# A change to a kernel

A Trainium2 kernel in raw Bass. Each change is traced through the code before it is run; then its result is given, and at the end why.

## The inputs

From the reference program:

~~~python
D_MODEL = 1024
BATCH = 1
SEQ = 512
DEPTH = 2
GDN_HEADS = 4
GDN_DK = 128
GDN_DV = 128
GDN_CHUNK = 64
CONV_K = 4
MLA_HEADS = 8
MLA_Q_LORA = 384
MLA_KV_LORA = 256
MLA_NOPE = 128
MLA_ROPE = 64
MLA_DV = 128
ROPE_THETA = 10000.0
Q_BLOCK = 128
LRU_WIDTH = 512
LRU_BLOCKS = 8
LRU_BW = LRU_WIDTH // LRU_BLOCKS
RG_C = 8.0
RMS_EPS = 1e-6
L2_EPS = 1e-6
GDN_WIDTH = GDN_HEADS * GDN_DV
MLA_WIDTH = MLA_HEADS * MLA_DV
MIX_WIDTH = GDN_WIDTH + MLA_WIDTH + LRU_WIDTH
MLA_QK = MLA_NOPE + MLA_ROPE
IN_SPLITS = (GDN_HEADS * GDN_DK, GDN_HEADS * GDN_DK, GDN_WIDTH, GDN_HEADS, GDN_HEADS, GDN_WIDTH,
             MLA_Q_LORA, MLA_KV_LORA, MLA_ROPE, MLA_WIDTH,
             LRU_WIDTH, LRU_WIDTH)
IN_WIDTH = sum(IN_SPLITS)
DEPTH_2 = 1
GRID_W = 64
CTX_LEN = 256
HEAD_DIM = 64
A_HEADS = 4
R_HEADS = 4
R_DK = 64
R_DV = 128
A_QK = A_HEADS * 2 * HEAD_DIM
A_V = A_HEADS * 2 * HEAD_DIM
R_QK = R_HEADS * R_DK
R_V = R_HEADS * R_DV
D_IN = 2 * A_QK + A_V + 2 * R_QK + 2 * R_V
def setup_inputs(seed=0):
    out = dict(first_inputs(seed))
    for name, value in second_inputs(seed + 1).items():
        if name != "x":
            out[name + "_2"] = value
    return out
def setup_inputs(seed=0):
    import zlib
    import numpy as np
    out = dict(_drawn_inputs(seed))
    spreads = {}
    factors = {'gdn_out_norm': 3.857,
     'mla_q_norm': 8.0,
     'mla_kv_norm': 8.0,
     'lru_b_r': 26.781,
     'lru_b_i': 20.252,
     'lambda_q2_2': 3.178,
     'lambda_k2_2': 8.0,
     'ret_norm_g_2': 3.54,
     'dattn_norm_g_2': 2.95}
    for name, (base, spread) in spreads.items():
        noise = np.random.default_rng([zlib.crc32(name.encode()), seed]).standard_normal(out[name].shape)
        drawn = base * np.exp(spread * noise) if base else spread * noise
        out[name] = __import__('jax').numpy.asarray(drawn.astype(out[name].dtype))
    for name, factor in factors.items():
        out[name] = (out[name] * factor).astype(out[name].dtype)
    return out
~~~

## The kernel

This version passes the check below. Parts that the changes do not touch are left out, as marked.

~~~python
import math
from contextlib import ExitStack
import numpy as np
import concourse.bass as bass
from concourse import mybir
P = 128
S = 512
D = 1024
KD = D // P
L = 2
CH = S // P
GH = 4
MH = 8
QL, KVL = 3, 2
LW = 4
NMIX = 16
# ... lines 17 to 27 left out
K0, Q0, V0, GZ0, LX0, LZ0, MQ0, MKV0, MKR, MZ0, NPROJ = 0, 4, 8, 12, 16, 20, 24, 27, 29, 30, 38
UQ0, UK0, UV0, NSTREAM = 38, 50, 58, 66
# ... lines 30 to 34 left out
K_ID, K_TRI, K_BIG, K_BIGT, K_PERM, K_COS, K_SIN, K_ONE, K_EPS, K_MHALF, NCONST = (
    0, 128, 256, 384, 512, 640, 1152, 1664, 1665, 1666, 1666 + 16)
def slots_of(plan):
    at, n = {}, 0
    for st in plan:
        if st[0] == "ada":
            at[st] = n
            n += 1
        elif st[0] == "proj":
            i = st[1]
            if i < UQ0:
                at[st] = n
                n += 1
            else:
                group, first = (2, UQ0) if i < UK0 else (4, UK0) if i < UV0 else (CH, UV0)
                if (i - first) % group == 0:
                    n += 1
                at[st] = n - 1
    return at, n
def layer_plan():
    rest = iter(range(NPROJ))
    plan = [("norm",), ("gates",), ("ada", 0)]
    def fill(n=1):
        plan.extend(("proj", next(rest)) for _ in range(n))
    fill(2)
    plan.append(("decay",))
    fill(2)
    plan.append(("l2sum", 0))
    fill()
    plan.append(("l2row", 0))
    fill(3)
    plan.append(("l2sum", 1))
    fill()
    plan.append(("l2row", 1))
    fill(4)
    for c in range(CH):
        plan.append(("prep", c))
        fill()
        plan.append(("first", c))
    for li in range(1, LEVELS + 1):
        plan += [("u", li, 0), ("u", li, 1)]
        fill()
        plan += [("x", li, 0), ("x", li, 1)]
    plan += [("wn", c) for c in range(CH)]
    for c in range(CH):
        plan.append(("value", c))
        fill()
        plan.append(("state", c))
        fill()
        plan.append(("gdnout", c))
    plan.append(("latsum",))
    plan.append(("lrugate", 0))
    plan.append(("lrugate", 1))
    fill()
    plan += [("latrow",), ("lrugate", 2), ("lrugate", 3)]
    plan += [("proj", i) for i in rest]
    spread, ada = [], iter(range(1, ADA_LAYER))
    for n, st in enumerate(plan):
        spread.append(st)
        if n >= 3 and st[0] in ("proj", "l2sum", "l2row", "prep", "decay") and not ("u", 1, 0) in spread:
            t = next(ada, None)
            if t is not None:
                spread.append(("ada", t))
# ... lines 98 to 105 stand in the diff
        plan.append(("proj", t))
        if t - UK0 < 4:
            plan.append(("rope", t - UK0))
    return plan
PLAN = layer_plan()
SLOT_AT, SLOT_OUT = slots_of(PLAN)
NSLOT = SLOT_OUT + 2 * KD
# ... lines 113 to 117 left out
def first_block(nc, stream, cols, gates_w, lru_w, mk, bf, xT, CST, cond, mod):
    ctx = ExitStack()
    with ctx:
        def sb(name, shape, dt=F32):
            return ctx.enter_context(nc.sbuf_tensor(name, shape, dt))
        def sem(name):
            return ctx.enter_context(nc.semaphore(name))
        bank = [ctx.enter_context(nc.psum_tensor(f"bank{i}", [P, 512], F32)) for i in range(8)]
        bank4 = [b[:].rearrange("p (h t) -> p h t", h=4) for b in bank]
        hT = sb("hT", [P, KD, S])
        mixed = sb("mixed", [P, NMIX, S])
# ... lines 129 to 133 left out
        wlru = sb("wlru", [P, LW, 2, P])
        arena = sb("arena", [P, 21 * 1024])
        lruu = sb("lruu", [P, LW, S])
# ... lines 137 to 148 left out
        lr = part(12, 4).rearrange("p (j t) -> p j t", j=LW)
        li_ = part(16, 4).rearrange("p (j t) -> p j t", j=LW)
        la = part(20, 4).rearrange("p (j t) -> p j t", j=LW)
        lm = part(24, 4).rearrange("p (j t) -> p j t", j=LW)
# ... lines 153 to 170 left out
        cpar, npar = small(456, 4), small(460, 4)
# ... lines 172 to 179 left out
        ident = CST[:, K_ID:K_ID + P]
# ... lines 181 to 183 left out
        s = {n: sem(n) for n in (
            "small_in squared norm_sum norm_sqrt norm_rec norm_row h_ready gates_mm soft_v soft_a "
            "decay_mm decay_v decay_a proj_mm conv_step silu_done evict_a square_done l2_sum l2_sqrt l2_rec "
            "l2_row l2_done prep_mm prep_v first_mm inv_v u_mm u_sb x_mm wn_mm wn_sb vn_mm vn_sb state_mm "
            "state_v osq_a osum_v opow_p on_v ot_mm gdn_done ada_mm ada_v lat_sq lat_sum lat_sqrt lat_rec lat_row lat_done "
            "lru_mm lru_sig lru_a lru_v rope_mm rope_v s_mm max_v exp_a soft2_v t_mm pt_v pt_a pv_mm mla_done out_mm x_done "
# ... lines 190 to 192 left out
        def proj_emptied(eng, i):
            if i < NPROJ and on_dve(i):
                eng.wait_ge(s["conv_step"], 4 * (count_before(i, True) + 1))
            elif i < GZ0:
                raise AssertionError
            else:
                eng.wait_ge(s["evict_a"], i - count_before(min(i, NPROJ), True) + 1)
# ... lines 200 to 204 left out
        ROPE_AT = {a[0]: n for n, a in enumerate([st[1:] for st in PLAN if st[0] == "rope"])}
        def rope_src(j):
            return MKR if j == 4 else UQ0 + 8 + j
        def evict_n(i):
            return i - count_before(min(i, NPROJ), True) + 1
# ... lines 210 to 216 left out
        with nc.Fori(0, L) as layer:
            with nc.Block() as block:
# ... lines 219 to 235 left out
                def _(pe):
# ... lines 237 to 245 left out
                    def row_of(dst, colv):
                        return mm(dst, colv.to_broadcast([P, P]), ident, start=True, stop=True)
# ... lines 248 to 266 left out
                    def proj(i):
# ... lines 268 to 277 left out
                        elif i < UK0:
                            t = i - UQ0
# ... lines 280 to 287 left out
                        elif i < UV0:
# ... lines 289 to 307 left out
                        if used:
                            owed.append(i)
                    def ada(t):
# ... lines 311 to 319 left out
                        owed.append(t)
# ... lines 321 to 328 left out
                    def l2sum(g):
# ... lines 330 to 333 left out
                        for h in range(GH):
                            for c in range(CH):
                                o = 32 + g * 16 + c * 4 + h
                                last = mm(bank[2][:, o:o + 1], mixed[:, 4 + 4 * g + h, c * P:(c + 1) * P], one,
# ... lines 338 to 350 left out
                    def prep(c):
# ... lines 352 to 363 left out
                        for h in range(GH):
                            last = nc.tensor.transpose(bank4[4][:, h, :], kT[:, c, h, :], ident)
                        last.then_inc(s["prep_mm"], 1)
                        for h in range(GH):
                            last = nc.tensor.transpose(bank4[5][:, h, :], vT[:, c, h, :], ident)
                        last.then_inc(s["prep_mm"], 1)
                    def first(c):
# ... lines 371 to 373 left out
                        for h in range(GH):
                            last = nc.tensor.transpose(bank4[6][:, h, :], nA[:, c, h, :], ident)
# ... lines 376 to 412 left out
                    def value(c):
# ... lines 414 to 422 left out
                    def state(c):
# ... lines 424 to 435 left out
                    def gdnout(c):
# ... lines 437 to 439 left out
                        for h in range(GH):
                            last = nc.tensor.transpose(bank4[7][:, h, :], on[:, h, :], ident)
                        last.then_inc(s["ot_mm"], 1)
                    def latsum():
# ... lines 444 to 449 left out
                        last.then_inc(s["lat_sum"], 1)
                    def latrow():
# ... lines 452 to 457 left out
                    def lrugate(j):
# ... lines 459 to 461 left out
                        else:
                            pe.wait_ge(s["lru_sig"], 2 * j)
                        for g in range(2):
                            mm(bank[3 + g][:], wlru[:, j, g, :], lruu[:, j, :], start=True, stop=True).then_inc(s["lru_mm"], 1)
                    def rope(j):
                        pe.wait_ge(s["evict_a"], evict_n(rope_src(j)))
# ... lines 468 to 473 left out
                    def scores(n):
# ... lines 475 to 477 left out
                        if n == 0:
                            pe.wait_ge(s["evict_a"], evict_n(NSTREAM - 1))
                            pe.wait_ge(s["rope_v"], 15)
                            pe.wait_ge(s["lru_sig"], 8)
# ... lines 482 to 488 left out
                    def turn(n):
# ... lines 490 to 493 left out
                        for k in range(q + 1):
                            last = nc.tensor.transpose(bank4[4 + n % 2][:, k, :], Pr[:, n % 3, k * P:(k + 1) * P], ident)
# ... lines 496 to 506 left out
                    def out(o):
                        if o >= 2:
                            pe.wait_ge(s["x_done"], o - 1)
                        if o == 0:
                            pe.wait_ge(s["mla_done"], MH)
                            pe.wait_ge(s["gdn_done"], CH)
                            pe.wait_ge(s["lru_v"], 24)
                        for half in range(2):
                            w = slot(SLOT_OUT + 2 * o + half)
                            for k in range(8):
                                last = mm(bank[o % 2][:], w[:, k * P:(k + 1) * P], mixed[:, half * 8 + k, :],
# ... lines 518 to 521 left out
                            owed.append(o)
                    do = {"norm": norm, "gates": gates, "proj": proj, "decay": decay, "l2sum": l2sum, "l2row": l2row,
                          "ada": ada, "prep": prep, "first": first, "u": u, "x": x_, "wn": wn, "value": value, "state": state,
                          "gdnout": gdnout, "latsum": latsum, "latrow": latrow, "lrugate": lrugate, "rope": rope}
# ... lines 526 to 538 left out
                def _(act):
                    af = nc.scalar.activation
                    def norm():
                        for k in range(KD):
# ... lines 543 to 547 left out
                            af(hT[:, k, :], xT[:, k, :], ACT.Square).then_inc(s["squared"], 1)
                        act.wait_ge(s["norm_sqrt"], 1)
                        af(hs, hs, ACT.Sqrt, bias=epsc, scale=1.0 / D).then_inc(s["norm_sqrt"], 1)
                    def gates():
                        act.wait_ge(s["soft_v"], 1)
                        gb = bank[7][:, 64:96].rearrange("p (c n) -> p c n", c=CH)
                        af(eb.rearrange("p (c n) -> p c n", c=CH), gb[:, :, 0:4], ACT.Exp, scale=-1.0).then_inc(s["soft_a"], 1)
                        af(ealog, col[:, C_ALOG:C_ALOG + 4], ACT.Exp).then_inc(s["soft_a"], 1)
                        act.wait_ge(s["soft_v"], 3)
                        af(e1, az, ACT.Exp, scale=-1.0).then_inc(s["soft_a"], 1)
                        act.wait_ge(s["soft_v"], 4)
                        af(ln1, w1, ACT.Ln).then_inc(s["soft_a"], 1)
                    def decay():
                        for c in range(CH):
                            act.wait_ge(s["decay_mm"], 2 + c)
                            af(X[:, c], bank4[3 + c], ACT.Exp).then_inc(s["decay_a"], 1)
                        act.wait_ge(s["decay_v"], 6)
                        af(egl, gl, ACT.Exp).then_inc(s["decay_a"], 1)
                        af(egc, gcc, ACT.Exp).then_inc(s["decay_a"], 1)
                        af(ekd, kdx, ACT.Exp).then_inc(s["decay_a"], 1)
                        for c in range(CH):
# ... lines 569 to 571 left out
                            af(nA[:, c], nA[:, c], ACT.Exp, scale=-1.0).then_inc(s["decay_a"], 1)
                            af(at[:, c], at[:, c], ACT.Exp).then_inc(s["decay_a"], 1)
                    def proj(i):
                        b = bank[i % 2]
                        if i < GZ0:
# ... lines 577 to 580 left out
                            if i < V0:
                                act.wait_ge(s["silu_done"], i + 1)
                                af(mixed[:, 4 + i, :].rearrange("p (c t) -> p c t", c=CH), dst, ACT.Square
# ... lines 584 to 588 left out
                        if GZ0 <= i < LX0:
                            af(mixed[:, i - GZ0, :], b[:], ACT.Silu).then_inc(s["evict_a"], 1)
                        elif LZ0 <= i < MQ0:
                            af(mixed[:, 12 + i - LZ0, :], b[:], ACT.Silu).then_inc(s["evict_a"], 1)
                        elif MQ0 <= i < MKR:
                            af(lat[:, i - MQ0, :], b[:], ACT.Copy).then_inc(s["evict_a"], 1)
                        elif i == MKR:
                            af(kpe[:], b[:], ACT.Copy).then_inc(s["evict_a"], 1)
                        elif i < NPROJ:
                            if i == MZ0:
                                act.wait_ge(s["l2_sum"], 2)
                            af(mixed[:, 4 + i - MZ0, :], b[:], ACT.Silu).then_inc(s["evict_a"], 1)
                        else:
                            if i == UQ0:
                                act.wait_ge(s["lru_v"], 24)
                                act.wait_ge(s["lat_sum"], 1)
                            if i < UQ0 + 8:
                                dst = qn[:, i - UQ0, :]
                            elif i < UK0:
                                dst = qpe[:, i - UQ0 - 8, :]
                            elif i < UV0:
                                dst = kn[:, i - UK0, :]
                            else:
                                half, c = divmod(i - UV0, CH)
                                dst = vtok[:, c, half * 512:(half + 1) * 512]
                            af(dst, b[:], ACT.Copy).then_inc(s["evict_a"], 1)
                    def l2sum(g):
                        act.wait_ge(s["l2_sum"], g + 1)
                        af(nrm[:, g * 16:g * 16 + 16], bank[2][:, 32 + g * 16:48 + g * 16], ACT.Sqrt, bias=epsc
# ... lines 618 to 628 left out
                    def value(c):
# ... lines 630 to 633 left out
                    def state(c):
# ... lines 635 to 640 left out
                    def latsum():
                        for k in range(QL + KVL):
                            act.wait_ge(s["evict_a"], evict_n(MQ0 + k))
# ... lines 644 to 646 left out
                        act.wait_ge(s["lat_sqrt"], 2)
                        af(ls, ls, ACT.Sqrt, bias=epsc).then_inc(s["lat_sqrt"], 1)
                    def lrugate(j):
                        for g in range(2):
                            act.wait_ge(s["lru_mm"], 2 * j + g + 1)
                            cb = (C_BR, C_BI)[g] + j
                            if j == 0 and g == 0:
# ... lines 654 to 670 stand in the diff
                    sc = float((128 + 64) ** -0.5)
                    for n in range(len(ATT) + 2):
                        if n < len(ATT):
                            h, q = ATT[n]
                            nk = (q + 1) * P
                            act.wait_ge(s["max_v"], 2 * (n + 1))
                            if n >= 3:
                                act.wait_ge(s["t_mm"], n - 2)
                            af(Pr[:, n % 3, 0:nk], bank[2 + n % 2][:, 0:nk], ACT.Exp, bias=mx[:, n % 4:n % 4 + 1], scale=sc,
# ... lines 680 to 688 left out
                def _(dve):
                    v = nc.vector
                    n_of = {}
                    def step(name, ins, wait=False):
                        n_of[name] = n_of.get(name, 0) + 1
                        ins.then_inc(s[name], 1)
                        if wait:
                            dve.wait_ge(s[name], n_of[name])
                    def norm():
                        for k in range(0, KD, 2):
# ... lines 699 to 702 left out
                            v.tensor_tensor(hT[:, k, :], xT[:, k, :], xT[:, k, :], ALU.mult).then_inc(s["squared"], 1)
# ... lines 704 to 709 left out
                        for k in range(KD):
                            v.scalar_tensor_tensor(hT[:, k, :], xT[:, k, :], col[:, C_GAIN + k:C_GAIN + k + 1], bank[2][:],
                                                   ALU.mult, ALU.mult).then_inc(s["h_ready"], 1)
                    def gates():
# ... lines 714 to 733 left out
                        step("soft_v", v.tensor_scalar(cpar, sp[:, 16:20], -8.0, None, ALU.mult))
                        step("soft_v", v.tensor_scalar(npar, sp[:, 16:20], 8.0, None, ALU.mult))
# ... lines 736 to 755 left out
                    def proj(i):
# ... lines 757 to 767 left out
                        else:
                            j = i - LX0
                            dst = lruu[:, j, :]
# ... lines 771 to 795 left out
                    def prep(c):
# ... lines 797 to 810 left out
                        idb = ident.unsqueeze(1).to_broadcast([P, GH, P])
# ... lines 812 to 819 left out
                    def x_(li, pair):
# ... lines 821 to 827 left out
                        dve.wait_ge(s["inv_v"], n_of["inv_v"])
# ... lines 829 to 832 left out
                    def state(c):
# ... lines 834 to 836 left out
                        if c < CH - 1:
# ... lines 838 to 845 left out
                            dve.wait_ge(s["state_v"], n_of["state_v"])
# ... lines 847 to 850 left out
                    def gdnout(c):
                        dve.wait_ge(s["ot_mm"], c + 1)
                        if c == 0:
                            dve.wait_ge(s["evict_a"], evict_n(LX0 - 1))
                        m4 = mixed[:, 0:4, c * P:(c + 1) * P]
                        v.scalar_tensor_tensor(m4, bank4[7], col[:, C_ON:C_ON + 1], m4, ALU.mult, ALU.mult
                                               ).then_inc(s["gdn_done"], 1)
                    def latsum():
                        dve.wait_ge(s["lat_sum"], 1)
                        b = bank[5][:, 0:20].rearrange("p (k c) -> p c k", c=CH)
                        v.tensor_reduce(ls[:, 0:4], b[:, :, 0:3], AX, ALU.add).then_inc(s["lat_sum"], 1)
                        v.tensor_reduce(ls[:, 4:8], b[:, :, 3:5], AX, ALU.add).then_inc(s["lat_sum"], 1)
                        dve.wait_ge(s["lat_sum"], 3)
                        v.tensor_scalar(ls[:, 0:4], ls[:, 0:4], 1.0 / (QL * P), None, ALU.mult).then_inc(s["lat_sqrt"], 1)
                        v.tensor_scalar(ls[:, 4:8], ls[:, 4:8], 1.0 / (KVL * P), None, ALU.mult).then_inc(s["lat_sqrt"], 1)
                        dve.wait_ge(s["lat_sqrt"], 3)
                        v.reciprocal(lrr, ls).then_inc(s["lat_rec"], 1)
                    def latrow():
                        for k in range(QL + KVL):
                            g = k // QL
                            dve.wait_ge(s["lat_row"], g + 1)
# ... lines 872 to 892 stand in the diff
                        step("rope_v", v.tensor_tensor(t, t, CST[:, K_COS:K_COS + S], ALU.mult))
                        step("rope_v", v.tensor_tensor(ropet[:, 0, :], bank[7][:], CST[:, K_SIN:K_SIN + S], ALU.mult), True)
# ... lines 895 to 901 stand in the diff
                    sc = float((128 + 64) ** -0.5)
                    for n in range(len(ATT) + 3):
                        if n < len(ATT):
                            h, q = ATT[n]
                            nk = (q + 1) * P
                            dve.wait_ge(s["s_mm"], n + 1)
                            mc = mx[:, n % 4:n % 4 + 1]
# ... lines 909 to 926 left out
                        if n >= 3 and ATT[n - 3][1] == 3:
                            h = ATT[n - 3][0]
                            dve.wait_ge(s["pv_mm"], h + 1)
                            if h == 0:
                                dve.wait_ge(s["evict_a"], evict_n(NPROJ - 1))
                            v.tensor_tensor(mixed[:, 4 + h, :], mixed[:, 4 + h, :], bank[6 + h % 2][:], ALU.mult
                                            ).then_inc(s["mla_done"], 1)
                    for o in range(KD):
                        dve.wait_ge(s["out_mm"], 2 * (o + 1))
                        v.tensor_tensor(xT[:, o, :], xT[:, o, :], bank[o % 2][:], ALU.add).then_inc(s["x_done"], 1)
# ... lines 937 to 953 left out
AH = 4
# ... lines 955 to 960 left out
EW2 = 2 * D
# ... lines 962 to 972 left out
def proj2_units():
    units = []
    for slot in range(DK0, DV0):
        units.append((slot, NC_, S))
        if slot < DQ0 or RK0 <= slot < RQ0:
            units.append((slot, 0, NC_))
    return units
UNITS = proj2_units()
def norm_helpers(nc, s, bank, epsc, one, ident, hs, hr, width):
    mm = nc.tensor.matmul
    def pe_part(pe, n, sq, chunks, row):
# ... lines 984 to 989 left out
        for c in range(chunks):
            last = mm(bank[row][:, c * P:(c + 1) * P], hr[:, c:c + 1].to_broadcast([P, P]), ident, start=True, stop=True)
        last.then_inc(s["norm_row"], 1)
    def act_part(act, n, src, sq, chunks):
# ... lines 994 to 997 left out
        nc.scalar.activation(hs[:, 0:chunks], hs[:, 0:chunks], ACT.Sqrt, bias=epsc, scale=1.0 / width
# ... lines 999 to 1011 left out
def second_mixer(nc, stream2, ctx_in, cols2, const2, xT, CST, mod, hT, h2rows):
    ctx = ExitStack()
    with ctx:
        def sb(name, shape, dt=F32):
            return ctx.enter_context(nc.sbuf_tensor(name, shape, dt))
        def sem(name):
            return ctx.enter_context(nc.semaphore(name))
        ps = ctx.enter_context(nc.psum_tensor("ps2", [P, 8, 512], F32))
        bank = [ps[:, i, :] for i in range(8)]
        bank4 = [b.rearrange("p (h t) -> p h t", h=4) for b in bank]
        h2T = hT[:, :, NC_:NT]
        mixed = sb("mixed2", [P, 2 * AH, S])
# ... lines 1024 to 1057 left out
        ident = CST[:, K_ID:K_ID + P]
# ... lines 1059 to 1061 left out
        s = {n: sem("b_" + n) for n in (
            "small_in ctx_in squared norm_sum norm_sqrt norm_rec norm_row x_ready mods h_scaled h_ready soft_v soft_a "
            "table_v table_a fc_v proj_mm evict_a evict_v dv_mm rope_mm rope_v s_mm max_v exp_a mix_v t_mm at_a pv_mm "
# ... lines 1065 to 1067 left out
        pe_norm, act_norm, dve_norm = norm_helpers(nc, s, bank, epsc, one, ident, hs, hr, D)
        XT = lambda k: xT[:, k, :]
# ... lines 1070 to 1080 left out
        def rope_unit(n):
            kind, t = ROPES[n]
            slot = {"k": DK0, "q": DQ0, "rk": RK0, "rq": RQ0}[kind] + t
            return next(u for u, (sl, a, _) in enumerate(UNITS) if sl == slot and a == NC_)
        UP = len(UNITS)
        DVU, RVU = UP, UP + KT
        def rope(pe, n):
# ... lines 1088 to 1092 left out
        def wait_evicted(eng, u):
            eng.wait_ge(s["evict_a"], u + 1)
# ... lines 1095 to 1099 left out
        with nc.Block() as block:
            @block.sync
            def _(sp_):
# ... lines 1103 to 1114 left out
                for c in range(CH):
                    sp_.wait_ge(s["turn_v"], c + 1)
                    sp_.wait_ge(s["turn_a"], c + 1)
                    sp_.dma_start(h2rows[c * P:(c + 1) * P, :], mixed[:, 2 * c:2 * c + 2, :].rearrange("p a n -> p (a n)")
# ... lines 1119 to 1121 left out
            def _(pe):
# ... lines 1123 to 1135 left out
                for u, (sl, a, n) in enumerate(UNITS):
# ... lines 1137 to 1145 left out
                    if u + 1 == UP or UNITS[u + 1][0] != sl:
                        held.append(sl)
                    for n_r in range(len(ROPES)):
                        if rope_unit(n_r) == u - 1:
                            rope(pe, n_r)
                for n_r in range(len(ROPES)):
                    if rope_unit(n_r) >= UP - 1:
                        rope(pe, n_r)
# ... lines 1154 to 1231 left out
                for h in range(2 * AH):
# ... lines 1233 to 1236 left out
                    for c in range(CH):
                        last = mm(bank[2 + h % 2][:, c * P:(c + 1) * P], rnn[:, 4 * h + c:4 * h + c + 1].to_broadcast([P, P]),
                                  ident, start=True, stop=True)
# ... lines 1240 to 1263 left out
            def _(act):
# ... lines 1265 to 1277 left out
                af(e1, az, ACT.Exp, scale=-1.0).then_inc(s["soft_a"], 1)
# ... lines 1279 to 1281 left out
                af(lamp, lamp, ACT.Exp).then_inc(s["soft_a"], 1)
                def evict(u):
# ... lines 1284 to 1286 left out
                    if sl < DQ0:
                        af(dk[:, sl - DK0, a:a + n], src, ACT.Copy).then_inc(s["evict_a"], 1)
                    elif sl < RK0:
                        af(dq[:, sl - DQ0, :], src, ACT.Copy).then_inc(s["evict_a"], 1)
                    elif sl < RQ0:
                        af(rk[:, sl - RK0, a:a + n], src, ACT.Copy).then_inc(s["evict_a"], 1)
                    elif sl < RG0:
                        af(rq[:, sl - RQ0, :], src, ACT.Copy).then_inc(s["evict_a"], 1)
                    else:
                        af(mixed[:, AH + sl - RG0, :], src, ACT.Silu).then_inc(s["evict_a"], 1)
                for u in range(UP):
                    evict(u)
                for h in range(AH):
                    for d in range(2):
                        i = 2 * h + d
                        act.wait_ge(s["table_v"], 3 * h + d + 1)
                        af(tmp[:, d, :], tmp[:, d, :], ACT.Exp).then_inc(s["table_a"], 1)
                    act.wait_ge(s["table_v"], 3 * (h + 1))
                    for d in range(2):
                        af((tmp[:, 0, 0:FC], tmp[:, 1, 0:FC])[d], dist[:, (Z_CF, Z_CB)[d] - ZO:(Z_CF, Z_CB)[d] - ZO + FC],
                           ACT.Exp, scale=lg[:, 4 * d + h:4 * d + h + 1]).then_inc(s["table_a"], 1)
# ... lines 1308 to 1330 left out
                af(ssn, bank[7][:, 0:32], ACT.Sqrt, bias=epsc, scale=1.0 / P).then_inc(s["hsum_a"], 1)
# ... lines 1332 to 1335 left out
                for c in range(CH):
                    act.wait_ge(s["turn_mm"], 2 * c + 2)
                    af(mixed[:, 2 * c + 1, :], bank[3], ACT.Copy).then_inc(s["turn_a"], 1)
            @block.vector
            def _(dve):
                v = nc.vector
                n_of = {}
                def step(name, ins, wait=False):
                    n_of[name] = n_of.get(name, 0) + 1
                    ins.then_inc(s[name], 1)
                    if wait:
                        dve.wait_ge(s[name], n_of[name])
# ... lines 1348 to 1445 left out
                for h in range(2 * AH):
                    dve.wait_ge(s["hrow_mm"], h + 1)
                    if h < AH:
                        step("head_v", v.scalar_tensor_tensor(mixed[:, h, :], mixed[:, h, :], dn, bank[2 + h % 2], ALU.mult,
                                                              ALU.mult))
                    else:
                        step("head_v", v.scalar_tensor_tensor(dq[:, h - AH, :], dq[:, h - AH, :], col[:, B_RN:B_RN + 1],
                                                              bank[2 + h % 2], ALU.mult, ALU.mult), True)
                        step("head_v", v.tensor_tensor(mixed[:, h, :], mixed[:, h, :], dq[:, h - AH, :], ALU.mult))
                for o in range(KD):
                    dve.wait_ge(s["out_mm"], o + 1)
                    step("x_done", v.scalar_tensor_tensor(xT[:, o, :], bank[o % 2], mod[:, 16 + o, 0:1], xT[:, o, :], ALU.mult,
# ... lines 1458 to 1462 left out
                for c in range(CH):
                    dve.wait_ge(s["turn_mm"], 2 * c + 1)
                    step("turn_v", v.tensor_copy(mixed[:, 2 * c, :], bank[2]))
# ... lines 1466 to 1472 left out
def experts(nc, stream2, route, router_w, cols2, up_w, down_w, xT, CST, mod, hT, h2rows, rows, out):
    ctx = ExitStack()
    with ctx:
        def sb(name, shape, dt=F32):
            return ctx.enter_context(nc.sbuf_tensor(name, shape, dt))
        def sem(name):
            return ctx.enter_context(nc.semaphore("c_" + name))
        ps = ctx.enter_context(nc.psum_tensor("ps3", [P, 8, 512], F32))
        bank = [ps[:, i, :] for i in range(8)]
        bank4 = [b.rearrange("p (h t) -> p h t", h=4) for b in bank]
# ... lines 1483 to 1512 left out
        xb = sb("xb", [P, UN, D])
# ... lines 1514 to 1517 left out
        y = sb("y", [P, 2, D])
        gs = y[:, 1, :].rearrange("p (t n) -> p t n", t=2)
        hs, hr = sb("hs3", [P, 4]), sb("hr3", [P, 4])
        ident = CST[:, K_ID:K_ID + P]
# ... lines 1522 to 1524 left out
        s = {n: sem(n) for n in (
            "cpy_v may_gather may_scatter small_in shared_in logit_mm sig_a route_v pos_mm row_mm shup_mm shsil_a shg_v shdn_mm shx_v xb_v "
            "cur_v hot_v info_mm idx_v xt_mm xt_a xt_v up_mm sil_a g_v gt_mm gt_a dn_mm y_a y_v "
            "acc_mm accx_v squared norm_sum norm_sqrt norm_rec norm_row fin_v out_done").split()}
# ... lines 1529 to 1534 left out
        def yt(c):
            return weights[:].rearrange("p a n -> p (a n)")[:, (c % 3) * TOPK * D:(c % 3 + 1) * TOPK * D]
        pe_norm, act_norm, dve_norm = norm_helpers(nc, s, bank, epsc, one, ident, hs, hr, D)
        XT = lambda k: xT[:, k, :]
# ... lines 1539 to 1542 left out
        with nc.Block() as block:
            @block.sync
            def _(sp):
# ... lines 1546 to 1568 left out
                for c in range(CH):
                    if c >= 3:
                        sp.wait_ge(s["acc_mm"], KD * (c - 2))
                    sp.dma_start(yt(c), rows[c * P * TOPK:(c + 1) * P * TOPK, :].rearrange("(p k) n -> p (k n)", k=TOPK)
# ... lines 1573 to 1581 left out
            def _(pe):
# ... lines 1583 to 1603 left out
                for o in range(KD):
# ... lines 1605 to 1608 left out
                    if o == 1:
                        pe.wait_ge(s["route_v"], N_EXPERT)
                        mm(bank[0][0:1, 0:P], ej[:], ident, start=True, stop=True).then_inc(s["row_mm"], 1)
# ... lines 1612 to 1623 left out
                def turn(i, u):
# ... lines 1625 to 1628 left out
                    for k in range(KD):
                        last = nc.tensor.transpose(bank4[1 + k // 4][:, k % 4, :], xb[:, u % UN, k * P:(k + 1) * P], ident)
# ... lines 1631 to 1643 left out
                def turn_g(i, u):
# ... lines 1645 to 1648 left out
                    for k in range(2):
                        last = nc.tensor.transpose(bank4[5][:, k, :], g[:, b, k * P:(k + 1) * P], ident)
                    last.then_inc(s["gt_mm"], 1)
                def down(i, u):
# ... lines 1653 to 1658 left out
                    for half in range(2):
                        for k in range(2):
                            last = mm(bank[6 + half], gT[:, b, k, :], wdn[:, u % UN, k * D + half * 512:k * D + half * 512 + 512],
# ... lines 1662 to 1683 left out
                up(last_i, UN - 1)
                turn_g(last_i, UN - 2)
                down(last_i, UN - 2)
                turn_g(last_i, UN - 1)
                down(last_i, UN - 1)
                for c in range(CH):
                    pe.wait_ge(rows_in[c], 16)
# ... lines 1691 to 1701 stand in the diff
            @block.scalar
            def _(act):
                af = nc.scalar.activation
                act.wait_ge(s["logit_mm"], 1)
                af(scores[:].rearrange("p c e -> p (c e)"), bank[0][:, 0:CH * NE], ACT.Sigmoid).then_inc(s["sig_a"], 1)
                for t in range(2):
                    act.wait_ge(s["shup_mm"], t + 1)
# ... lines 1709 to 1786 left out
            def _(dve):
                v = nc.vector
                n_of = {}
                def step(name, ins, wait=False):
                    n_of[name] = n_of.get(name, 0) + 1
                    ins.then_inc(s[name], 1)
                    if wait:
                        dve.wait_ge(s[name], n_of[name])
# ... lines 1795 to 1828 left out
                assert n_of["route_v"] == N_MASK, n_of["route_v"]
# ... lines 1830 to 1851 left out
                assert n_of["route_v"] == N_EXPERT, n_of["route_v"]
# ... lines 1853 to 1865 left out
                assert n_of["route_v"] == N_ROUTE, n_of["route_v"]
                for o in range(KD):
                    dve.wait_ge(s["shdn_mm"], o + 1)
                    step("shx_v", v.scalar_tensor_tensor(xT[:, o, :], bank[5 + o % 2], mod[:, 40 + o, 0:1], xT[:, o, :],
# ... lines 1870 to 1932 left out
                blocks(0, (1, 2))
                with dve.Fori(0, last_i) as i:
                    blocks(i, LOOP)
                gate(last_i, UN - 1)
                yev(last_i, UN - 2)
                yev(last_i, UN - 1)
                for c in range(CH):
# ... lines 1940 to 1946 stand in the diff
                for k in range(KD):
                    step("fin_v", v.scalar_tensor_tensor(h2T[:, k, :], XT(k), fn[:, k:k + 1], bank[3], ALU.mult, ALU.mult))
        nc.all_engine_barrier()
def tiled(w, cols):
    part = w[:, cols]
    n = part.shape[0] // P
    return np.ascontiguousarray(part.reshape(n, P, -1).transpose(1, 0, 2)).reshape(P, -1)
def span(a, n=P):
    return list(range(a, a + n))
def first_stream(i, l):
# ... lines 1957 to 1961 left out
    slots.append(tiled(w_in, span(at["mkr"], 64) * 2))
# ... lines 1963 to 1965 left out
    for t in range(6):
        slots.append(np.concatenate([uq[2 * t], uq[2 * t + 1], np.zeros((P, SLOT - 768), w_uq.dtype)], axis=1))
    uk = [tiled(w_ukv, span(256 * h)) for h in range(8)]
    slots += [np.concatenate(uk[4 * t:4 * t + 4], axis=1) for t in range(2)]
    for half in range(2):
        slots.append(tiled(w_ukv, sum((span(256 * (4 * half + h) + 128) for h in range(4)), [])))
    for o in range(8):
        for half in range(2):
            slots.append(tiled(w_out[1024 * half:1024 * half + 1024], span(P * o)))
    ada = [tiled(i["ada_w_2"][0], span(P * t)) for t in range(l * ADA_LAYER, (l + 1) * ADA_LAYER)]
    own = iter(slots)
    ordered = []
    for st in PLAN:
        if st[0] == "ada":
            ordered.append(ada[st[1]])
        elif st[0] == "proj" and SLOT_AT[st] == len(ordered):
            ordered.append(next(own))
# ... lines 1983 to 1995 left out
def lru_blocks(i, l):
    out = np.zeros((P, LW, 2, P), np.float32)
    for g, name in enumerate(("lru_w_r", "lru_w_i")):
        w = i[name][l]
        for j in range(LW):
# ... lines 2001 to 2058 left out
def expert_weights(i):
    w1, w3, w2 = (i[n][0] for n in ("exp_w1_2", "exp_w3_2", "exp_w2_2"))
    up = np.concatenate([w1, w3], axis=2).reshape(NE, KD, P, 2 * DE).transpose(0, 2, 1, 3).reshape(NE, P, EW)
    down = w2.reshape(NE, 2, P, D).transpose(0, 2, 1, 3).reshape(NE, P, EW2)
# ... lines 2063 to 2102 left out
def build(nc, x, ctx_in, cond_in, stream, cols, gates_w, lru_w, const, masks, stream2, cols2, const2, route, router_w,
          up_w, down_w, out):
    h2rows = nc.dram_tensor("h2rows", [S, D], F32, kind="Internal").ap()
    rows = nc.dram_tensor("expert_rows", [S * TOPK, D], F32, kind="Internal").ap()
    with ExitStack() as outer:
        xT = outer.enter_context(nc.sbuf_tensor("xT", [P, KD, S], F32))
        CST = outer.enter_context(nc.sbuf_tensor("CST", [P, NCONST], F32))
        mod = outer.enter_context(nc.sbuf_tensor("mod", [P, NADA, 2], F32))
        start_in = outer.enter_context(nc.semaphore("start_in"))
        with ExitStack() as first:
# ... lines 2113 to 2118 left out
            with nc.Block() as block:
                @block.sync
                def _(sp):
                    sp.dma_start(cond_raw[:].rearrange("p k n -> p (k n)"), cond_in).then_inc(start_in, 16)
                    sp.dma_start(xT[:].rearrange("p k n -> p (k n)"), x).then_inc(start_in, 16)
# ... lines 2124 to 2137 left out
            first_block(nc, stream, cols, gates_w, lru_w, mk, bf, xT, CST, cond, mod)
        hT = outer.enter_context(nc.sbuf_tensor("hT2", [P, KD, NT], F32))
        second_mixer(nc, stream2, ctx_in, cols2, const2, xT, CST, mod, hT, h2rows)
        experts(nc, stream2, route, router_w, cols2, up_w, down_w, xT, CST, mod, hT, h2rows, rows, out)
def by_channels(a):
    return np.ascontiguousarray(a.T.reshape(KD, P, -1).transpose(1, 0, 2)).reshape(P, -1)
def kernel(**inputs):
    import concourse.bacc as bacc
    from concourse.bass_utils import run_bass_kernel_spmd
    i = {name: np.asarray(value) for name, value in inputs.items()}
# ... lines 2148 to 2173 left out
    return np.ascontiguousarray(got.reshape(P, KD, S).transpose(2, 1, 0).reshape(1, S, D))
~~~

## The check

Each version is built for the chip and then run in the instruction-level simulator with its race detector on. The run must end, and the outputs must be finite and agree with the reference within bounds. A version can fail by a data race, a semaphore race, a deadlock, NaN or inf, wrong values, a read of memory that it has not written, or a refusal by the build. The simulator fills memory that was never written with NaN and refuses most reads of bytes that still belong to an earlier tile.

## Change 1, to the kernel above

~~~diff
--- before.py
+++ after.py
@@ -98,8 +98,9 @@
     assert next(ada, None) is None
     spread.insert(spread.index(("u", 1, 0)), ("adaout",))
     plan = spread
-    plan.append(("lruscan",))
+    scan = iter([("lrudecay", j) for j in range(LW)] + [("lruscan", j) for j in range(LW)])
     for t in range(UQ0, UQ0 + 12):
+        plan += [st for st in (next(scan, None),) if st]
         plan.append(("proj", t))
     plan.append(("rope", 4))
     for t in range(UK0, NSTREAM):
@@ -654,17 +655,16 @@
                                 act.wait_ge(s["state_mm"], 7)
                             af((lr, li_)[g][:, j, :], bank[3 + g][:], ACT.Sigmoid, bias=col[:, cb:cb + 1]
                                ).then_inc(s["lru_sig"], 1)
-                    def lruscan():
-                        for j in range(LW):
-                            act.wait_ge(s["lru_sig"], 2 * j + 1)
-                            af(la[:, j, :], lr[:, j, :], ACT.Exp, scale=cpar[:, j:j + 1]).then_inc(s["lru_a"], 1)
-                            act.wait_ge(s["lru_sig"], 8)
-                            af(lr[:, j, :], lr[:, j, :], ACT.Tanh, scale=npar[:, j:j + 1]).then_inc(s["lru_a"], 1)
-                        for j in range(LW):
-                            act.wait_ge(s["lru_v"], 3 * (j + 1))
-                            af(lm[:, j, :], lm[:, j, :], ACT.Sqrt).then_inc(s["lru_a"], 1)
+                    def lrudecay(j):
+                        act.wait_ge(s["lru_sig"], 2 * j + 1)
+                        af(la[:, j, :], lr[:, j, :], ACT.Exp, scale=cpar[:, j:j + 1]).then_inc(s["lru_a"], 1)
+                        act.wait_ge(s["lru_sig"], 8)
+                        af(lr[:, j, :], lr[:, j, :], ACT.Tanh, scale=npar[:, j:j + 1]).then_inc(s["lru_a"], 1)
+                    def lruscan(j):
+                        act.wait_ge(s["lru_v"], 3 * (j + 1))
+                        af(lm[:, j, :], lm[:, j, :], ACT.Sqrt).then_inc(s["lru_a"], 1)
                     do = {"norm": norm, "gates": gates, "proj": proj, "decay": decay, "l2sum": l2sum, "u": u, "wn": wn,
-                          "value": value, "state": state, "latsum": latsum, "lrugate": lrugate, "lruscan": lruscan}
+                          "value": value, "state": state, "latsum": latsum, "lrugate": lrugate, "lrudecay": lrudecay, "lruscan": lruscan}
                     for name, *args in PLAN:
                         if name in do:
                             do[name](*args)
@@ -872,21 +872,19 @@
                             c = C_QN + k if g == 0 else C_KVN + k - QL
                             v.scalar_tensor_tensor(lat[:, k, :], lat[:, k, :], col[:, c:c + 1], bank[6 + g][:], ALU.mult,
                                                    ALU.mult).then_inc(s["lat_done"], 1)
-                    def lruscan():
-                        for j in range(LW):
-                            dve.wait_ge(s["lru_a"], 2 * j + 2)
-                            step("lru_v", v.tensor_tensor(lm[:, j, :], la[:, j, :], la[:, j, :], ALU.mult), True)
-                            step("lru_v", v.scalar_tensor_tensor(lm[:, j, :], lm[:, j, :], 1.0, lr[:, j, :], ALU.add, ALU.mult))
-                            step("lru_v", v.tensor_tensor(li_[:, j, :], li_[:, j, :], lruu[:, j, :], ALU.mult), True)
-                        for j in range(LW):
-                            dve.wait_ge(s["lru_a"], 8 + j + 1)
-                            step("lru_v", v.tensor_tensor(li_[:, j, :], li_[:, j, :], lm[:, j, :], ALU.mult), True)
-                            step("lru_v", v.tensor_tensor_scan(lruu[:, j, :], la[:, j, :], li_[:, j, :], 0.0, ALU.mult,
-                                                               ALU.add), True)
-                            if j == 0:
-                                dve.wait_ge(s["evict_a"], evict_n(MQ0 - 1))
-                            step("lru_v", v.tensor_tensor(mixed[:, 12 + j, :], mixed[:, 12 + j, :], lruu[:, j, :], ALU.mult))
-                        dve.wait_ge(s["lru_v"], n_of["lru_v"])
+                    def lrudecay(j):
+                        dve.wait_ge(s["lru_a"], 2 * j + 2)
+                        step("lru_v", v.tensor_tensor(lm[:, j, :], la[:, j, :], la[:, j, :], ALU.mult), True)
+                        step("lru_v", v.scalar_tensor_tensor(lm[:, j, :], lm[:, j, :], 1.0, lr[:, j, :], ALU.add, ALU.mult))
+                        step("lru_v", v.tensor_tensor(li_[:, j, :], li_[:, j, :], lruu[:, j, :], ALU.mult), True)
+                    def lruscan(j):
+                        dve.wait_ge(s["lru_a"], 8 + j + 1)
+                        step("lru_v", v.tensor_tensor(li_[:, j, :], li_[:, j, :], lm[:, j, :], ALU.mult), True)
+                        step("lru_v", v.tensor_tensor_scan(lruu[:, j, :], la[:, j, :], li_[:, j, :], 0.0, ALU.mult,
+                                                           ALU.add), True)
+                        if j == 0:
+                            dve.wait_ge(s["evict_a"], evict_n(MQ0 - 1))
+                        step("lru_v", v.tensor_tensor(mixed[:, 12 + j, :], mixed[:, 12 + j, :], lruu[:, j, :], ALU.mult), True)
                     def rope(j):
                         t = kpe[:] if j == 4 else qpe[:, j, :]
                         dve.wait_ge(s["rope_mm"], ROPE_AT[j] + 1)
@@ -895,7 +893,7 @@
                         step("rope_v", v.tensor_tensor(t, t, ropet[:, 0, :], ALU.add), True)
                     do = {"norm": norm, "gates": gates, "proj": proj, "decay": decay, "l2sum": l2sum, "l2row": l2row,
                           "adaout": adaout, "prep": prep, "first": first, "x": x_, "state": state, "gdnout": gdnout, "latsum": latsum,
-                          "latrow": latrow, "lruscan": lruscan, "rope": rope}
+                          "latrow": latrow, "lrudecay": lrudecay, "lruscan": lruscan, "rope": rope}
                     for name, *args in PLAN:
                         if name in do:
                             do[name](*args)
@@ -1691,11 +1689,11 @@
                     if c == 0:
                         pe.wait_ge(s["xt_a"], n * UN)
                         pe.wait_ge(s["xt_v"], n * UN)
-                    else:
-                        pe.wait_ge(s["accx_v"], KD * c)
+                    elif c >= 2:
+                        pe.wait_ge(s["accx_v"], KD * (c - 1))
                     for k in range(KD):
                         for m in range(TOPK):
-                            last = mm(bank4[1 + k // 4][:, k % 4, :], yt(c)[:, m * D + k * P:m * D + (k + 1) * P], ident,
+                            last = mm(bank4[1 + 4 * (c % 2) + k // 4][:, k % 4, :], yt(c)[:, m * D + k * P:m * D + (k + 1) * P], ident,
                                       start=(m == 0), stop=(m == TOPK - 1))
                         last.then_inc(s["acc_mm"], 1)
                 pe_norm(pe, 0, XS, CH, 3)
@@ -1940,7 +1938,7 @@
                     for k in range(KD):
                         if k % 4 == 0:
                             dve.wait_ge(s["acc_mm"], KD * c + k + 4)
-                        step("accx_v", v.scalar_tensor_tensor(xT[:, k, c * P:(c + 1) * P], bank4[1 + k // 4][:, k % 4, :],
+                        step("accx_v", v.scalar_tensor_tensor(xT[:, k, c * P:(c + 1) * P], bank4[1 + 4 * (c % 2) + k // 4][:, k % 4, :],
                                                               mod[:, 40 + k, 0:1], xT[:, k, c * P:(c + 1) * P], ALU.mult,
                                                               ALU.add), c == CH - 1 and k == KD - 1)
                 dve_norm(dve, 0, XT, XS, CH)
~~~

### Trace

1. The diff, in order.
 - Hunk 1 (`layer_plan`): the single `("lruscan",)` becomes eight entries, `lrudecay` 0..3 and `lruscan` 0..3, one placed before each of the first eight projections from `UQ0`=38.
 - Hunk 2 (ACT): `lruscan()` is split into `lrudecay(j)` (Exp to `la`, Tanh in `lr`, two `lru_a`) and `lruscan(j)` (Sqrt in `lm`, one `lru_a`). The dictionary is extended.
 - Hunk 3 (DVE): the same split. Each half makes three `lru_v` steps. The last multiply now waits for itself, and the closing `lru_v` wait goes.
 - Hunk 4 (DVE dictionary): adds `lrudecay`.
 - Hunk 5 (PE, experts): accumulation banks become `1 + 4 * (c % 2) + k // 4`. The wait becomes `accx_v >= KD * (c - 1)` from c=2.
 - Hunk 6 (DVE, experts): reads the same new banks.

2. The new plan tail. The iterator has 4+4=8 items and the loop has 12 trips, so `next(scan, None)` gives None for t=46..49. The order is: `lrudecay 0`, `proj 38`, `lrudecay 1`, `proj 39`, `lrudecay 2`, `proj 40`, `lrudecay 3`, `proj 41`, `lruscan 0`, `proj 42`, `lruscan 1`, `proj 43`, `lruscan 2`, `proj 44`, `lruscan 3`, `proj 45`, then `proj 46` to `proj 49`. `slots_of` counts only "ada" and "proj", whose relative order is unchanged, so the weight slots and `NSLOT` stay as they were. The PE dictionary has neither name, as it had no `lruscan` before. Nothing goes wrong in the stream order.

3. Counts on `lru_a` and `lru_v`. ACT makes 2 increments per `lrudecay`, 8 in all, then 1 per `lruscan`, 12 in all. DVE waits `2 * j + 2` = 2, 4, 6, 8 and then `8 + j + 1` = 9..12, which match. DVE makes 3 `lru_v` per `lrudecay`, 12 in all, and 3 per `lruscan`, which gives 24. ACT's Sqrt waits 3, 6, 9, 12, which match. The value 24 is therefore reached only after the last step of `lruscan(3)`.

4. Who waits for 24, and where? In ACT's `proj(i)` the last branch has:
 `if i == UQ0:` / `act.wait_ge(s["lru_v"], 24)` / `act.wait_ge(s["lat_sum"], 1)`.
 No hunk touches these lines. Does i=38 reach them? `i < GZ0` (12) is false, `GZ0 <= i < LX0` is 12..15, `LZ0 <= i < MQ0` is 20..23, `MQ0 <= i < MKR` is 24..28, `MKR` is 29, and `i < NPROJ` is 38 < 38, false. So the else branch runs. `proj_emptied` agrees that units from `NPROJ` upward are evicted on `evict_a`, ACT's semaphore.

5. ACT by hand in layer 0.
 - `lrudecay(0)`: waits `lru_sig >= 1` and then 8, both met by the eight Sigmoids of the `lrugate` entries, all earlier in the plan. Exp and Tanh bring `lru_a` to 2.
 - `proj(38)`: waits `lru_v >= 24`.
 - The next ACT work that raises `lru_a` is `lrudecay(1)`, behind that wait in the same instruction stream. A sequencer takes its instructions in stream order, and the Trainium skill's TensorE page gives ACT and DVE queues as strict FIFO, so nothing behind the wait runs ahead of it.

6. DVE by hand.
 - `lrudecay(0)`: `lru_a >= 2` is met, and three steps bring `lru_v` to 3.
 - `lrudecay(1)`: `dve.wait_ge(s["lru_a"], 4)` with `lru_a` at 2. The two missing increments are the Exp and Tanh of ACT's `lrudecay(1)`.
 So ACT waits for `lru_v` 24 while it stands at 3, and DVE waits for `lru_a` 4 while it stands at 2. Each needs the other. The cycle does not depend on timing.

7. Could another producer complete 24? The printed increments of `lru_v` are only the DVE's `step("lru_v", ...)` calls, 12 + 12. An omitted extra increment would also upset the thresholds 3, 6, 9, 12 guarding `lm`. Could the value be left over from an earlier layer? In layer 0 there is no earlier layer. Before the change ACT's whole `lruscan()` stood ahead of `proj(38)`, so all twelve `lru_a` increments were issued before the wait; the new interleaving removes exactly that property.

8. PE meanwhile. It issues `proj 38` and `proj 39` into banks 0 and 1 when their inputs are ready, and then needs `evict_a` for unit 38 before bank 0 can be reused. That eviction is behind ACT's wait, so PE also stops. Nothing on PE raises `lru_a` or `lru_v`.

9. Does anything race before the stall? What executes of the new code is ACT's Exp and Tanh for j=0 and DVE's three steps for j=0, with the same operands and waits as before. `lm[:, 0]` is written by the first step, which carries a wait (`True`), then read by the second. `lr[:, 0]` is read after `lru_a >= 2`, thus after Tanh. Exp reads `lr[:, 0]` before Tanh overwrites it in place on the same engine; between them stands only a `lru_sig` wait, an order that was already there, a write after read. The query evictions into `qn` never start, so whatever arena overlap that wait guards cannot be violated. Nothing new is met earlier.

10. The removed closing wait on DVE. `dve.wait_ge(s["lru_v"], n_of["lru_v"])` covered the last multiply into `mixed[:, 12 + j, :]`; now `True` on each such step waits for it. With j=3 the wait is for 24. No loss of order there.

11. Experts, c=0..3. c=0 uses banks 1, 2; c=1 uses 5, 6; c=2 uses 1, 2 after `accx_v >= 8`, which is all of c=0's reads; c=3 uses 5, 6 after `accx_v >= 16`, all of c=1's. DVE waits `acc_mm >= 8c + 4` and `8c + 8` before each bank, so with c=1 it reads bank 5 at 12 and bank 6 at 16. The reader's bank index equals the writer's. PE writing 5, 6 while DVE reads 1, 2 touches different banks.

12. The first use of banks 5 and 6 at c=1: could earlier reads of `bank4[5]` (the turned gate) or `bank[6 + half]` (the down product) still be running? Bank 5's reader must finish before `down` can use `gT`. For bank 6, `pe.wait_ge(rows_in[c], 16)` precedes the matmuls, and the load behind it reads `rows`, which are made from the evicted `y`. The scatter waits that complete this chain are left out, so it is closed only as far as the printed lines go. `pe_norm` uses banks 3 and 7, outside both pairs.

13. Weighing. Steps 4 to 6 give a certain cycle in the first layer: ACT's untouched `lru_v >= 24` at unit 38 now stands ahead of the `lru_a` increments on which those 24 depend. The only open point, step 12, lies in the third block and is never reached. The forecast is a deadlock between ACT and DVE, with PE stopped behind them.

Verdict before the run: it deadlocks (chance of passing: 2 in 100).

### Result

The version deadlocked.

~~~text
DeadlockException: Deadlock detected!
simulate(): machine quiescent with 8 timeline(s) still parked — deadlock:
  Core 0: DVE waits for ACT, ACT waits for DVE.
  The program has branches, so an instruction said to be still to come may never run.
  Core 0: DVE is stuck at I-3265 (TensorTensor, kernel.py:877): lru_a (Sem153) is 2 and must be >= 4. ACT I-2536 (Activation, kernel.py:660) adds 1 on each pass of its loop, and ACT is stuck in that loop at I-2541; 11 more instructions would add to it.
  Core 0: ACT is stuck at I-2541 (EventSemaphore, just before kernel.py:615): lru_v (Sem154) is 3 and must be >= 24. DVE I-3259 (TensorTensor, kernel.py:877) adds 1 on each pass of its loop, and DVE is stuck in that loop at I-3265; 23 more instructions would add to it.
  Core 0: SP is stuck at I-8313 (FusedRegOps, just before kernel.py:233): slot_used (Sem168) is 62 and must be >= 63. PE I-293 (Matmult, kernel.py:275) adds 1 on each pass of its loop, and PE is stuck in that loop at I-1627; 86 more instructions would add to it.
  Core 0: PL is stuck at I-3749 (EventSemaphore, just after kernel.py:940): barrier_Pool_Activation_PE_DVE_SP_gather (Sem96) is 0 and must be >= 4. DVE I-3744 (Drain, just after kernel.py:934) would add 1, but comes 265 instructions after I-3265, where DVE is stuck; 39 more instructions would add to it.
  Core 0: PE is stuck at I-1627 (EventSemaphore, just before kernel.py:285): evict_a (Sem117) is 22 and must be >= 23. ACT I-2339 (Activation, kernel.py:
~~~

## Trying a fix

Steps 4 to 6 found this. `act.wait_ge(s["lru_v"], 24)` precedes `proj(38)`'s eviction, hence `lrudecay(1)`: ACT sees `lru_v` 3, DVE sees `lru_a` 2 below 4. The repair puts all eight entries before `UQ0`, between the projections left in `rest`, and keeps the wait guarding the arena.

~~~diff
--- before.py
+++ after.py
@@ -88,5 +88,9 @@
     fill()
     plan += [("latrow",), ("lrugate", 2), ("lrugate", 3)]
-    plan += [("proj", i) for i in rest]
+    scan = iter([("lrudecay", j) for j in range(LW)] + [("lruscan", j) for j in range(LW)])
+    for i in rest:
+        plan += [st for st in (next(scan, None),) if st]
+        plan.append(("proj", i))
+    plan += scan
     spread, ada = [], iter(range(1, ADA_LAYER))
     for n, st in enumerate(plan):
@@ -99,7 +103,5 @@
     spread.insert(spread.index(("u", 1, 0)), ("adaout",))
     plan = spread
-    scan = iter([("lrudecay", j) for j in range(LW)] + [("lruscan", j) for j in range(LW)])
     for t in range(UQ0, UQ0 + 12):
-        plan += [st for st in (next(scan, None),) if st]
         plan.append(("proj", t))
     plan.append(("rope", 4))
~~~

All 12 `lru_a` increments now precede ACT's wait, so DVE can reach 24. Projection order and weight slots stay the same, and all four `lrugate` entries come first. The new risk is that `la` and `lm` are written earlier, over arena space whose other uses are left out; PE's order before the last gates likely covers it. The experts' banks 5 and 6 are now reached and their chain is only partly printed. Both risks look small. Chance of passing: 86 in 100.

The patched version passed the check.

The pass confirms that the cycle is gone in the simulator; the patched version was not run on a chip. The patch cures the fault and keeps the split, but gives up the interleaving with projections 38 to 45. "between the projections left in `rest`" is loose: `plan += scan` puts any entries left over together. That the wait guards the arena, and that PE's order covers it, are guesses at left-out lines. No run tested the experts' hunks alone.

## Why change 1 failed

The rule is in the code: an engine's own stream must not wait for a count that needs its later instructions. In the kernel before the change ACT's whole `lruscan()` stood ahead of the query projections, so every `lru_a` increment that the count depended on was issued before the wait. A chip would hang too; the Trainium skill's page on debugging hangs names unsatisfiable semaphore waits as a cause.

The trace in hindsight. The forecast was right. Steps 4 to 6 decided it, and the values that they derived are those reported. Step 8's stall of PE is also confirmed: `evict_n(38)` = 38 - 16 + 1 = 23, against 22. Step 12 was left partly open because the scatter waits are omitted; the failing run never reached the experts. The patched version keeps the experts' hunks, since the repair touches only `layer_plan`, so its pass found no fault there in the simulator, which proves nothing for a chip. Step 7 excluded a hidden `lru_v` increment by inference; the message's 3 of 24 agrees.

To carry over. When a stage is split and interleaved with work on the same engine, find every wait in the interleaved work for a count that the stage raises, and check that no instruction needed to reach the count, directly or through another engine, now stands behind it in that engine's stream.
